# Two transformer blocks: mLSTM, attention, FFN; state-space, pooling, product-key layer

A Trainium2 kernel in Tile, and a series of changes to it. Each change is traced through the code, then its result is given.

The residual stream stays in SBUF as `xT` with 1024 features in eight slices of 128 partitions and 256 tokens along the free axis. `proj` takes a streamed weight slab split into a high and a low part by `prep`, and `mm3` accumulates three matmuls per slice in a PSUM tile, which `V` or `S` then evacuates. `residual` adds each projected slice to `xT`, writes the scaled high and low parts of the next input to `hH` and `hL`, and gathers the sum of squares from which `rstd_of` makes the normalisation factor. Between the blocks `xT` is itself normalised with `rstdf` and `pc("nf", k)`, by `rescale` inside the gate loop of the second block. Tiles come from pools with fixed slot counts; data dependences between engines are tracked from tile accesses, and `after` adds pure issue-order edges.

## The inputs

The reference program's inputs, by name, type and shape:

~~~text
x: float32 [1, 256, 1024]
c: float32 [1, 1024]
positions: int32 [1, 256]
ada_w: float32 [1, 1024, 6144]
ada_b: float32 [1, 6144]
norm1_g: float32 [1, 1024]
norm2_g: float32 [1, 1024]
normf_g: float32 [1024]
w_in: float32 [1, 1024, 5640]
b_in: float32 [1, 5640]
conv_w: float32 [1, 4, 1024]
conv_b: float32 [1, 1024]
m_norm_g: float32 [1, 512]
p_mlstm: float32 [1, 512, 1024]
p_moba: float32 [1, 512, 1024]
w_out: float32 [1, 1024, 1024]
w_gate: float32 [1, 1024, 2816]
w_up: float32 [1, 1024, 2816]
w_down: float32 [1, 2816, 1024]
c_2: float32 [1, 1024]
w_ada_2: float32 [1, 1024, 6144]
b_ada_2: float32 [1, 6144]
norm_mix_2: float32 [1, 1024]
norm_ffn_2: float32 [1, 1024]
w_in_2: float32 [1, 1024, 3088]
pool_w_2: float32 [1, 4, 128, 128]
pool_b_2: float32 [1, 4, 128]
pool_scale_2: float32 [1, 4, 128]
conv_w_2: float32 [1, 4, 1536]
conv_b_2: float32 [1, 1536]
dt_bias_2: float32 [1, 16]
a_log_2: float32 [1, 16]
d_skip_2: float32 [1, 16]
ssd_norm_2: float32 [1, 1024]
w_out_2: float32 [1, 1536, 1024]
w_query_2: float32 [1, 1024, 2048]
sub_keys1_2: float32 [1, 8, 128, 128]
sub_keys2_2: float32 [1, 8, 128, 128]
expert_down_2: float32 [1, 16384, 1024]
expert_up_2: float32 [1, 16384, 1024]
norm_final_2: float32 [1024]
~~~

## The kernel

This version passes the check below. Parts that the changes do not touch are left out, as marked.

~~~python
from contextlib import ExitStack
import numpy as np
import concourse.bass as bass
import concourse.tile as tile
from concourse import mybir
from concourse._compat import with_exitstack
F32 = mybir.dt.float32
F32R = mybir.dt.float32r
BF = mybir.dt.bfloat16
F16 = mybir.dt.float16
I32 = mybir.dt.int32
U32 = mybir.dt.uint32
AF = mybir.ActivationFunctionType
OP = mybir.AluOpType
AX = mybir.AxisListType
P = 128
T = 256
TE = T + 2
D = 1024
KD = 8
NF = 22
BIG = 1.0e30
TWO_PI = 6.283185307179586
MAGIC = 12582912.0
PI_F = 3.1415925
GSC = 32768.0
PRM = [
# ... lines 28 to 32 left out
PO = {}
# ... lines 34 to 37 left out
NPRM = _o
CST = [("ident", 128), ("iota", 128), ("invf", 1), ("half_pi", 1)]
CS1 = [("mA", 256), ("tri", 128), ("selr", 512), ("sel4", 512), ("selt", 128), ("rotT", 128)]
CS3 = [("mB", 128), ("invc", 64)]
CO = {}
NCST = []
# ... lines 44 to 49 left out
MIX = list(range(12))
WO2 = [(a, f) for f in MIX for a in range(3)] + [(a, f) for a in range(3, 8) for f in MIX]
@with_exitstack
def two_block_kernel(ctx, tc, I, out, dbg=None):
    nc = tc.nc
    V, S, G, PE = nc.vector, nc.scalar, nc.gpsimd, nc.tensor
    const = ctx.enter_context(tc.tile_pool(name="const", bufs=1))
    ppool = ctx.enter_context(tc.tile_pool(name="pp", bufs=3, space=bass.MemoryType.PSUM))
    spool = ctx.enter_context(tc.tile_pool(name="sp", bufs=5, space=bass.MemoryType.PSUM))
    rawp = ctx.enter_context(tc.tile_pool(name="raw", bufs=4))
    hip = ctx.enter_context(tc.tile_pool(name="hi", bufs=3))
    lop = ctx.enter_context(tc.tile_pool(name="lo", bufs=3))
    hpool = ctx.enter_context(tc.tile_pool(name="hp", bufs=1))
    front = ctx.enter_context(ExitStack())
    smallp = front.enter_context(tc.tile_pool(name="small", bufs=2))
    adap = front.enter_context(tc.tile_pool(name="ada", bufs=2))
    ring = [0]
    def rawt():
        ring[0] += 1
        if ring[0] % 3 == 0 and "back" not in cur:
            return adap.tile([P, 1024], F32, name="ada")
        return rawp.tile([P, 1024], F32, name="raw")
    cur = {}
    tab = {"pre": None, "ops": []}
    def after(ins, prev):
        tc.add_manual_dep(ins.ins, prev.ins.name, mybir.DependencyInfo(
            mybir.DependencyClass.NoSync, mybir.DependencyReason.DATA), reason="issue order")
    def table(name):
        p = S.preload_act_table_set(name)
        for o in tab["ops"] or [tab["pre"]]:
            if o is not None:
                after(p, o)
        tab["pre"], tab["ops"] = p, []
    def lnexp():
        table("natural_log_exp_and_others")
    def silu_set():
        table("silu_and_others")
    def act(*a, **k):
        i = S.activation(*a, **k)
        after(i, tab["pre"])
        tab["ops"].append(i)
        return i
    def pp():
        return ppool.tile([P, 512], F32, name="pp")
    def sp():
        return spool.tile([P, 512], F32, name="sp")
    prm = const.tile([P, NPRM], F32, name="prm")
    cst = [const.tile([P, NCST[0]], F32, name="cst"), None, None]
    xT = const.tile([P, KD, T], F32, name="xT")
    hH = hpool.tile([P, KD, TE], F32R, name="hH")
    hL = hpool.tile([P, KD, TE], F32R, name="hL")
    cur["crow"] = crow = smallp.tile([P, D], F32, name="crow", bufs=1)
    mod = const.tile([P, 96], F32, name="mod")
    gs = const.tile([P, 4, KD], F32, name="gs")
    ones = const.tile([P, P], F32, name="ones")
    def dma(dst, src):
        tc.keep_in_program_order(nc.sync.dma_start(dst, src))
    p1 = ExitStack()
    q1 = p1.enter_context(tc.tile_pool(name="q1", bufs=1))
    smo = q1.tile([P, 4, T], F32, name="smo")
    vm = q1.tile([P, 2, 512], F32, name="vm")
# ... lines 111 to 117 left out
    eps = const.tile([P, 1], F32, name="eps")
    V.memset(eps, 1e-6)
    eps2 = const.tile([P, 1], F32, name="eps2")
    V.memset(eps2, 1e-12)
    def pc(n, i=0, w=1):
        o, _ = PO[n]
        return prm[:, o + i:o + i + w]
    def cs_(n):
        t, o, w = CO[n]
        return cst[t][:, o:o + w]
# ... lines 128 to 130 left out
    def ada_list(w, ms, kind="g"):
        return [(kind[(i * KD + k) % len(kind)], I["ada%d" % w][m, k], (w, m, k)) for i, m in enumerate(ms) for k in range(KD)]
    def w_items(name, n, mix=(), lo=0):
        at = {}
        for j, a in enumerate(mix):
            at.setdefault(lo + (j * (n - lo)) // len(mix), []).append(a)
        for i in range(n):
            items.append(("w", I[name][i], None))
            items.extend(at.get(i, []))
    late = []
    def front_ada(k):
        if k < KD:
            items.append(("d", I["ada1"][1, k], (1, 1, k)))
            items.append(("g" if k else "d", I["ada1"][0, k], (1, 0, k)))
# ... lines 145 to 160 left out
    LA = 2 if 1 else 3
    st = {"pos": 0, "prep": 0}
    held = {}
    def prep(pos):
# ... lines 165 to 168 left out
        while st["prep"] < min(upto, len(items)):
# ... lines 170 to 173 left out
            elif kind == "w":
                raw = rawt()
                dma(raw, ap)
                hi = hip.tile([P, 1024], F32R, name="hi")
                lo = lop.tile([P, 1024], F32R, name="lo")
# ... lines 179 to 197 left out
        def rest():
            if kind == "g":
                S.activation(raw, raw, AF.Copy, accum_out=mod[:, o:o + 1])
            if k == KD - 1 and (w, m) not in ((1, 0), (1, 1)):
                V.tensor_tensor(mod[:, o - 7:o + 1], mod[:, o - 7:o + 1], pc("ab%d" % w, m * 8, 8), OP.add)
# ... lines 203 to 208 left out
    def flush():
        while pending:
            pending.pop(0)()
    def ada_run():
        while st["pos"] < len(items) and items[st["pos"]][0] != "w":
            i = st["pos"]
            prep(i)
            flush()
            if items[i][0] != "c":
                do_ada(items[i][0], held.pop(i), items[i][2])
            st["pos"] += 1
    def nxt():
        flush()
        ada_run()
        i = st["pos"]
        prep(i)
        st["pos"] += 1
        return held.pop(i)
    def mcol(w, m, k):
        o = (w - 1) * 48 + m * 8 + k
        return mod[:, o:o + 1]
    def mm3(ps, lh, ll, rh, rl, start, stop):
        m = PE.matmul(ps, lh, rh, start=start, stop=False)
        PE.matmul(ps, lh, rl, start=False, stop=False)
        PE.matmul(ps, ll, rh, start=False, stop=stop)
        return m
    cur["h"] = (hH, hL, T)
    def proj(ps):
        hi, lo = nxt()
        mH, mL, n = cur["h"]
        for k in range(KD):
            b = slice(k * P, (k + 1) * P)
            m = mm3(ps[:, :n], hi[:, b], lo[:, b], mH[:, k, :n], mL[:, k, :n], k == 0, k == KD - 1)
            if k == 0 and lag["wait"]:
                lag["wait"] -= 1
                if lag["wait"] == 0:
                    after(m, lag["mm"])
    lag = {"wait": 0}
    gens = []
    def tick():
        if gens:
            try:
                next(gens[0])
            except StopIteration:
                gens.pop(0)
    def drain_gens():
        while gens:
            tick()
    def rstd_of(ps, n, name, bias=None, pool=None):
        pool = pool or smallp
        l = pool.tile([P, T], F32, name="lnt", bufs=1)
        act(l, ps, AF.Ln, bias=eps if bias is None else bias, scale=1.0 / n)
        r = pool.tile([P, T], F32, name=name, bufs=1)
        act(r, l, AF.Exp, scale=-0.5)
        cur["lnt"] = l
        return r
    def sumsq_mm(ps, sq, k, n):
        PE.matmul(ps, ones, sq, start=(k == 0), stop=(k == n - 1))
    def square(src, scale=None):
        sq = smallp.tile([P, T], F32, name="sq", bufs=3)
        if scale is None:
            S.activation(sq, src, AF.Square)
        else:
            S.activation(sq, src, AF.Square, scale=scale)
        return sq
    def make_gs(i, w, msc, gname):
        V.scalar_tensor_tensor(gs[:, i], mod[:, (w - 1) * 48 + msc * 8:][:, :8], 1.0, pc(gname, 0, 8), OP.add, OP.mult)
    def mod_tile(dH, dL, rstd, i, w, msh, k, pool=None, split=False):
        t = (pool or smallp).tile([P, T], F32, name="mt", bufs=3)
# ... lines 278 to 287 left out
    def modulate(dH, dL, rstd, i, w, msh, pool=None):
        for k in range(KD):
            mod_tile(dH, dL, rstd, i, w, msh, k, pool, True)
        cur["h"] = (dH, dL, T)
    def residual(emit, w, m, gi, wsh, msh, dH, dL, scale=None, plain=False, post=None, wait=2):
        acc = smallp.tile([P, T], F32, name="acc", bufs=1)
        accp = smallp.tile([P, T], F32, name="accp", bufs=1) if plain else None
        o_ = sp()
        sh = mod[:, (wsh - 1) * 48 + msh * 8:][:, :8].unsqueeze(2).to_broadcast([P, KD, 2])
        S.activation(dH[:, :, T:], sh, AF.Copy)
        V.tensor_tensor(dL[:, :, T:], sh, dH[:, :, T:].bitcast(F32), OP.subtract)
        for e in range(8):
            ps = cur["ob"][e] if e in cur.get("ob", {}) else pp()
            emit(ps, e)
            g = gs[:, gi, e:e + 1]
            src = ps[:, :T]
            if post is not None:
                src = smallp.tile([P, T], F32, name="mt", bufs=3)
                V.tensor_tensor(src, ps[:, :T], post, OP.mult)
            V.scalar_tensor_tensor(xT[:, e], src, mcol(w, m, e), xT[:, e], OP.mult, OP.add)
            S.activation(dH[:, e, :T], xT[:, e], AF.Copy, scale=g)
            V.scalar_tensor_tensor(dL[:, e, :T], xT[:, e], g, dH[:, e, :T].bitcast(F32), OP.mult, OP.subtract)
            sq = square(xT[:, e], None if scale is None else scale[:, e:e + 1])
            if e == 0:
                V.tensor_copy(acc, sq)
            elif e < 7:
                V.tensor_tensor(acc, acc, sq, OP.add)
            else:
                PE.matmul(o_[:, :T], ones, acc, start=True, stop=False)
                lag["mm"] = PE.matmul(o_[:, :T], ones, sq, start=False, stop=True)
                lag["wait"] = wait
            if plain:
                sq = square(xT[:, e])
                if e == 0:
                    V.tensor_copy(accp, sq)
                else:
                    V.tensor_tensor(accp, accp, sq, OP.add)
        cur["h"] = (dH, dL, TE)
        return o_, accp
# ... lines 327 to 331 left out
    def load_bias_row(dst, ap):
        dma(dst, bass.AP(tensor=ap.tensor, offset=ap.offset, ap=[[0, P], [1, D]]))
    def late2():
        cur["c"] = adap.tile([P, D], F32, name="ada")
        load_bias_row(cur["c"], I["cr"][1:2])
    late.append(late2)
    with p1:
        w1 = p1.enter_context(tc.tile_pool(name="w1", bufs=2))
        cst[1] = q1.tile([P, NCST[1]], F32, name="cst1")
        posr = q1.tile([P, T], I32, name="posr")
        bv = q1.tile([P, D], F32, name="bv")
        wif = q1.tile([P, KD, 64], F32, name="wif")
        def late1():
            dma(cst[0], I["cst0"])
            pa = I["pos"]
            dma(posr, bass.AP(tensor=pa.tensor, offset=pa.offset, ap=[[0, P], [1, T]]))
            dma(wif, I["wif"])
            dma(cst[1], I["cst1"])
        late.insert(0, late1)
        sin_t = q1.tile([P, T], F32, name="sin_t")
        cos_t = q1.tile([P, T], F32, name="cos_t")
        sx = q1.tile([P, 512], F32, name="sx", tag="rt")
        for k in range(4):
# ... lines 355 to 357 left out
            else:
                sq = q1.tile([P, 512], F32, name="sx%d" % k, tag=("ro", "rin", "E")[k - 1])
# ... lines 360 to 373 left out
        nA = const.tile([16, 1], F32, name="nA")
# ... lines 375 to 385 left out
            def mv():
                for th in range(2):
                    tb = slice(th * P, th * P + P)
                    mm3(mvs[th], hH[:, k, tb], hL[:, k, tb], oh[:, 512:], ol[:, 512:], k == 0, k == KD - 1)
# ... lines 390 to 403 left out
        wifH = q1.tile([P, KD, 64], F32R, name="wifH")
        wifL = q1.tile([P, KD, 64], F32R, name="wifL")
# ... lines 406 to 410 left out
        li = q1.tile([4, T], F32, name="li")
        fp = q1.tile([4, T], F32, name="fp")
        S.activation(li, gp[0:4, :T], AF.Identity, bias=pc("bif")[0:4])
        S.activation(fp, gp[32:36, :T], AF.Identity, bias=pc("bif")[32:36])
        grow = q1.tile([4, T], F32, name="grow")
        Mrow = q1.tile([4, T], F32, name="Mrow")
        thr = q1.tile([4, T], F32, name="thr")
        Frow = q1.tile([4, T], F32, name="Frow")
        t4 = q1.tile([4, T], F32, name="t4")
        l4 = q1.tile([4, T], F32, name="l4")
# ... lines 421 to 424 left out
        o4 = q1.tile([4, T], F32, name="o4")
# ... lines 426 to 431 left out
        trig = q1.tile([P, 4, T], F32, name="trig", tag="ro")
# ... lines 433 to 453 left out
        zp = [q1.tile([P, 3 + T], F32, name="zp%d" % i) for i in range(4)]
        for z in zp:
            G.memset(z[:, 0:3], 0.0)
        qk = q1.tile([P, 8, T], F32, name="qk")
        def conv(z, wn, wi, acc, eng=V):
            eng.tensor_scalar(acc, z[:, 0:T], pc(wn, wi * 4), 0.0, op0=OP.mult, op1=OP.add)
            for j in range(1, 4):
                V.scalar_tensor_tensor(acc, z[:, j:j + T], pc(wn, wi * 4 + j), acc, OP.mult, OP.add)
        for i in range(8):
# ... lines 463 to 465 left out
            acc = w1.tile([P, T], F32, name="acc")
# ... lines 467 to 483 left out
        hm = q1.tile([P, 4, T], F32, name="hm")
        lnexp()
        def mlstm():
# ... lines 487 to 489 left out
            gcol = q1.tile([P, 2, 4], F32, name="gcol")
            V.tensor_copy(gcol, gcp[:, :8].rearrange("p (s h) -> p s h", s=2))
            E = q1.tile([P, 4, 384], F32, name="E")
# ... lines 493 to 520 left out
            da = w1.tile([P, T], F32, name="da", bufs=1)
            S.activation(da, dn[:, :T], AF.Abs)
            V.tensor_tensor(da, da, dn[:, T:], OP.max)
            rd = w1.tile([P, T], F32, name="rd", bufs=1)
# ... lines 525 to 536 left out
            for hp in range(2):
                rb = sp()
                for j in range(2):
                    h = 2 * hp + j
                    PE.matmul(rb[:, j * T:(j + 1) * T], selr[:, h * P:(h + 1) * P], rd, start=True, stop=True)
                rs = w1.tile([P, 512], F32, name="rs", bufs=3)
                S.activation(rs, rb, AF.Copy)
                V.tensor_tensor(hm[:, 2 * hp:2 * hp + 2].rearrange("p a b -> p (a b)"), nps[hp], rs, OP.mult)
                yield
            for hp in range(2):
                hv = hm[:, 2 * hp:2 * hp + 2].rearrange("p a b -> p (a b)")
                sq = w1.tile([P, 512], F32, name="sq5", tag="rs", bufs=3)
                S.activation(sq, hv, AF.Square)
                ms = sp()
                PE.matmul(ms, ones, sq, start=True, stop=True)
                ln = w1.tile([P, 512], F32, name="ln5", tag="rs", bufs=3)
                act(ln, ms, AF.Ln, scale=1.0 / P, bias=eps)
                act(ln, ln, AF.Exp, scale=-0.5)
                V.tensor_tensor(hv, hv, ln, OP.mult)
                yield
        gens.append(mlstm())
        rin = q1.tile([P, 8, T], F32, name="rin")
        ro = q1.tile([P, 8, T], F32, name="ro")
        cb = cos_t[:, None, :].to_broadcast([P, 2, T])
        sb_ = sin_t[:, None, :].to_broadcast([P, 2, T])
        def rope(i):
            ps = sp()
            PE.matmul(ps, cs_("rotT"), rin[:, i:i + 2].rearrange("p a t -> p (a t)"), start=True, stop=True)
            rt = w1.tile([P, 2, T], F32, name="rot", tag="rs", bufs=3)
            V.tensor_tensor(ro[:, i:i + 2], rin[:, i:i + 2], cb, OP.mult)
            V.tensor_tensor(rt, ps.rearrange("p (a t) -> p a t", a=2), sb_, OP.mult)
            V.tensor_tensor(ro[:, i:i + 2], ro[:, i:i + 2], rt, OP.add)
        for i in range(8):
            ps = pp()
            proj(ps)
            S.activation(rin[:, i], ps[:, :T], AF.Identity, bias=pc("baq" if i < 4 else "bak", i % 4))
            tick()
            if i % 2 == 0 and i:
                rope(i - 2)
        rope(6)
        va = q1.tile([P, 2, 512], F32, name="va")
        vproj(va, 512)
        drain_gens()
        ya = q1.tile([P, 2, 4, T], F32R, name="ya", tag="qk")
        yaH, yaL = ya[:, 0], ya[:, 1]
        identb = q1.tile([P, P], BF, name="identb")
        V.tensor_copy(identb, ident)
        trib = q1.tile([P, P], BF, name="trib")
        V.tensor_copy(trib, cs_("tri"))
        def moba():
            P1 = q1.tile([P, 8, T], F32, name="P1", tag="rin")
            P0 = q1.tile([P, 8, P], F32, name="P0", tag="rt")
            nm = q1.tile([P, 16], F32, name="nm")
            sm = q1.tile([P, 16], F32, name="sm")
            for tt in (1, 0):
                ns = (tt + 1) * P
                for c in range(4):
                    ps = sp()
                    rows = slice(64 * (c % 2), 64 * (c % 2) + 64)
                    for j in range(2):
                        r = 2 * (c // 2) + j
                        PE.matmul(ps[:, j * T:j * T + ns], ro[rows, r, tt * P:(tt + 1) * P], ro[rows, 4 + r, :ns], start=True, stop=False)
                        PE.matmul(ps[:, j * T + tt * P:j * T + ns], identb, trib, start=False, stop=True)
                    c0 = tt * 8 + c * 2
                    V.tensor_reduce(nm[:, c0:c0 + 2], ps.rearrange("p (g s) -> p g s", g=2)[:, :, :ns], AX.X, OP.max)
                    V.tensor_scalar(nm[:, c0:c0 + 2], nm[:, c0:c0 + 2], -0.125, None, op0=OP.mult)
                    for j in range(2):
                        h = 4 * (c // 2) + 2 * j + c % 2
                        dst = P1[:, h] if tt else P0[:, h]
                        act(dst, ps[:, j * T:j * T + ns], AF.Exp, scale=0.125, bias=nm[:, c0 + j:c0 + j + 1],
                            accum_out=sm[:, c0 + j:c0 + j + 1])
                    if c % 2:
                        yield
            rc = q1.tile([P, 16], F32, name="rc")
            V.reciprocal(rc, sm)
            def norm(hp):
                for h in (2 * hp, 2 * hp + 1):
                    for tt, Pt in enumerate((P0, P1)):
                        c = tt * 8 + 4 * (h // 4) + 2 * (h % 2) + h // 2 % 2
                        V.tensor_scalar(Pt[:, h], Pt[:, h], rc[:, c:c + 1], None, op0=OP.mult)
            norm(0)
            yield
            for hp in range(4):
                ptile = w1.tile([P, 2, 384], F32, name="PT")
                for j in range(2):
                    h = 2 * hp + j
                    tp = sp()
                    PE.transpose(tp[:, 0:P], P0[:, h], ident)
                    PE.transpose(tp[:, P:T], P1[:, h, 0:P], ident)
                    PE.transpose(tp[:, T:384], P1[:, h, P:T], ident)
                    S.activation(ptile[:, j], tp[:, :384], AF.Copy)
                if hp < 3:
                    norm(hp + 1)
                yield
                yp = sp()
                for j in range(2):
                    h = 2 * hp + j
                    PE.matmul(yp[64 * j:64 * j + 64, 0:T], va[:, 0, h * 64:h * 64 + 64], ptile[:, j, 0:T], start=True, stop=False)
                    PE.matmul(yp[64 * j:64 * j + 64, P:T], va[:, 1, h * 64:h * 64 + 64], ptile[:, j, T:], start=False, stop=True)
                S.activation(yaH[:, hp], yp[:, :T], AF.Copy)
                V.tensor_tensor(yaL[:, hp], yp[:, :T], yaH[:, hp].bitcast(F32), OP.subtract)
        gens.append(moba())
        sg = q1.tile([P, 8, 2, T], F32, name="sg")
        for ab in range(2):
            for i in range(8):
                ps = pp()
                proj(ps)
                S.activation(sg[:, i, ab], ps[:, :T], AF.Identity, bias=pc("bga" if ab == 0 else "bgb", i))
                tick()
        drain_gens()
# ... lines 647 to 651 left out
        ymH = q1.tile([P, 4, T], F32R, name="ymH", tag="vm")
        ymL = q1.tile([P, 4, T], F32R, name="ymL", tag="E")
        for h in range(4):
            V.scalar_tensor_tensor(hm[:, h], hm[:, h], pc("mng", h), smo[:, h], OP.mult, OP.mult)
            S.activation(ymH[:, h], hm[:, h], AF.Copy)
            V.tensor_tensor(ymL[:, h], hm[:, h], ymH[:, h].bitcast(F32), OP.subtract)
        act(sg, sg, AF.Sigmoid)
        mgH = q1.tile([P, 8, T], F32R, name="mgH", tag="rin")
        mgL = q1.tile([P, 8, T], F32R, name="mgL", tag="ro")
        nfe = const.tile([P, KD], F32, name="nfe")
        V.tensor_tensor(nfe, pc("nf", 0, 8), pc("nf", 0, 8), OP.mult)
        V.tensor_scalar(nfe, nfe, 1e-6, None, op0=OP.add)
        for e in range(8):
            ps = pp()
            hi, lo = nxt()
            for j, (yH, yL) in enumerate(((ymH, ymL), (yaH, yaL))):
                for k in range(4):
                    b = slice((j * 4 + k) * P, (j * 4 + k + 1) * P)
# ... lines 670 to 672 left out
        for e in range(8):
            S.activation(mgH[:, e], sg[:, e, 0], AF.Copy)
            V.tensor_tensor(mgL[:, e], sg[:, e, 0], mgH[:, e].bitcast(F32), OP.subtract)
        lnexp()
        act(nfe, nfe, AF.Ln)
        act(nfe, nfe, AF.Exp, scale=0.5)
        cur["h"] = (mgH, mgL, T)
        ada_run()
        flush()
        make_gs(1, 1, 4, "n2")
        o2, _ = residual(lambda ps, e: proj(ps), 1, 2, 1, 1, 3, hH, hL)
        r2 = rstd_of(o2[:, :T], D, "rstd")
    silu_set()
    with ExitStack() as p2:
        fpool = p2.enter_context(tc.tile_pool(name="ff", bufs=1))
        w2 = p2.enter_context(tc.tile_pool(name="w2", bufs=2))
        fH = fpool.tile([P, NF, T], F32R, name="fH")
        fL = fpool.tile([P, NF, T], F32R, name="fL")
        nH = fpool.tile([P, KD, T], F32R, name="nH")
        nL = fpool.tile([P, KD, T], F32R, name="nL")
        def prescaled(ps, rstd, name, pool):
            t = pool.tile([P, T], F32, name=name)
            c = pool.tile([P, 1], F32, name=name + "c")
            V.tensor_copy(c, ps[:, T:T + 1])
            V.tensor_tensor(t, ps[:, :T], rstd, OP.mult)
            return t, c
        for f in range(NF):
# ... lines 700 to 702 left out
            proj(pu)
            s_ = w2.tile([P, T], F32, name="fs")
            fv = w2.tile([P, T], F32, name="fv")
            if f < 4:
                t, c = prescaled(pg, r2, "tg", w2)
                act(s_, t, AF.Silu, bias=c)
                t, c = prescaled(pu, r2, "tu", w2)
# ... lines 710 to 712 left out
                V.tensor_tensor(fv, s_, pu[:, :T], OP.mult)
            if f == 1:
                modulate(nH, nL, r2, 1, 1, 3)
                cur["h"] = (hH, hL, TE)
            if f == 4 - 1:
                cur["h"] = (nH, nL, T)
            S.activation(fH[:, f], fv, AF.Copy)
            V.tensor_tensor(fL[:, f], fv, fH[:, f].bitcast(F32), OP.subtract)
        lnexp()
        def down(ps, e):
            for f in range(NF):
                b = e * NF + f
                if b % 8 == 0:
                    cur["s"] = nxt()
                hi, lo = cur["s"]
                c = slice((b % 8) * P, (b % 8 + 1) * P)
                mm3(ps[:, :T], hi[:, c], lo[:, c], fH[:, f], fL[:, f], f == 0, f == NF - 1)
        ada_run()
        flush()
        make_gs(2, 2, 1, "nmix")
        V.tensor_tensor(gs[:, 2], gs[:, 2], pc("nf", 0, 8), OP.mult)
        o2, accp = residual(down, 1, 5, 2, 2, 0, hH, hL, scale=nfe, plain=True, wait=2)
        rb = rstd_of(o2[:, :T], D, "rstd", eps2)
        o3 = sp()
        PE.matmul(o3[:, :T], ones, accp, start=True, stop=True)
        rstdf = rstd_of(o3[:, :T], D, "rstdf")
    if dbg is not None:
        dma(dbg, xT)
    with ExitStack() as p3:
        q3 = p3.enter_context(tc.tile_pool(name="q3", bufs=1))
        w3 = p3.enter_context(tc.tile_pool(name="w3", bufs=2))
        cst[2] = q3.tile([P, NCST[2]], F32, name="cst2")
        G.dma_start(cst[2], I["cst2"])
        wdt = q3.tile([P, KD, 16], F32, name="wdt")
        G.dma_start(wdt, I["wdt"])
        plw = q3.tile([P, 4, P], F32, name="plw")
        G.dma_start(plw, I["plw"])
        wdtH = q3.tile([P, KD, 16], F32R, name="wdtH")
        wdtL = q3.tile([P, KD, 16], F32R, name="wdtL")
        S.activation(wdtH, wdt, AF.Copy)
        V.tensor_tensor(wdtL, wdt, wdtH.bitcast(F32), OP.subtract)
        nH = q3.tile([P, KD, T], F32R, name="nH")
        nL = q3.tile([P, KD, T], F32R, name="nL")
        mixP = q3.tile([P, 4, 2, T], F32R, name="mixP")
        zp = [q3.tile([P, 3 + T], F32, name="yp%d" % i) for i in range(3)]
        for z in zp:
            G.memset(z[:, 0:3], 0.0)
        up = [q3.tile([P, 16 + T], F32, name="up%d" % i) for i in range(4)]
# ... lines 761 to 763 left out
        for k in range(KD):
            mm3(dp[0:16, :TE], wdtH[:, k], wdtL[:, k], hH[:, k], hL[:, k], k == 0, k == KD - 1)
        dt = q3.tile([16, T], F32, name="dt")
        da_ = q3.tile([16, T], F32, name="da_")
        ea = q3.tile([16, T], F32, name="ea")
        Arow = q3.tile([16, T], F32, name="Arow")
        dc = q3.tile([16, 1], F32, name="dc")
        V.tensor_tensor(dc, dp[0:16, T:T + 1], pc("dtb")[0:16], OP.add)
        V.tensor_tensor(dt, dp[0:16, :T], rb[0:16], OP.mult)
        S.activation(dt, dt, AF.Identity, bias=dc)
        S.activation(ea, dt, AF.Abs)
        act(ea, ea, AF.Exp, scale=-1.0)
        act(ea, ea, AF.Ln, bias=1.0)
        V.scalar_tensor_tensor(dt, dt, 0.0, ea, OP.max, OP.add)
        V.tensor_scalar(da_, dt, nA, -1.0, op0=OP.mult, op1=OP.mult)
        o16 = q3.tile([16, T], F32, name="o16", tag="ea")
        V.memset(o16, 1.0)
        V.tensor_tensor_scan(Arow, o16, da_, 0.0, OP.mult, OP.add)
        xc = q3.tile([P, 12, T], F32, name="xc")
        cols = q3.tile([P, 2, 2, 16], F32, name="cols")
        xtok = q3.tile([P, 2, D], F32, name="xtok")
        cbT = q3.tile([P, 2, 384], F32, name="cbT")
        ArH = q3.tile([16, 384], F32R, name="ArH")
        ArL = q3.tile([16, 384], F32R, name="ArL")
        id16 = q3.tile([16, 16], F32R, name="id16")
        S.activation(id16, ident[0:16, 0:16], AF.Copy)
        identb = q3.tile([P, P], BF, name="identb")
        V.tensor_copy(identb, ident)
        trib = q3.tile([P, P], BF, name="trib")
        V.tensor_copy(trib, cs_("mB"))
        yv = q3.tile([P, 8, T], F32, name="yv")
        M = q3.tile([P, 16, 384], F32, name="M")
        zc = [0]
        def xtile(i):
            ps = pp()
            proj(ps)
            z = zp[zc[0] % 3]
            zc[0] += 1
            if cur["h"][2] == TE:
                c = w3.tile([P, 1], F32, name="zc")
                V.tensor_copy(c, ps[:, T:T + 1])
                V.tensor_tensor(z[:, 3:], ps[:, :T], rb, OP.mult)
                S.activation(z[:, 3:], z[:, 3:], AF.Identity, bias=c)
            else:
                S.activation(z[:, 3:], ps[:, :T], AF.Copy)
            conv(z, "cw2", i, xc[:, i], V if i in (6, 7) else G)
        def xsilu(i):
            act(xc[:, i], xc[:, i], AF.Silu, bias=pc("cb2", i))
        cp = sp()
        for a, src in enumerate((dt, Arow)):
            for sb in range(2):
                c0 = (a * 2 + sb) * 16
                PE.matmul(cp[:, c0:c0 + 16], src[:, sb * P:(sb + 1) * P], ident[0:16, 0:16], start=True, stop=True)
        V.tensor_copy(cols, cp[:, :64].rearrange("p (a s h) -> p a s h", a=2, s=2))
        V.tensor_scalar(cols[:, 1], cols[:, 1], -1.0, None, op0=OP.mult)
        S.activation(ArH[:, :T], Arow, AF.Copy)
        V.tensor_tensor(ArL[:, :T], Arow, ArH[:, :T].bitcast(F32), OP.subtract)
        S.activation(ArH[:, T:], Arow[:, P:], AF.Copy)
        V.tensor_tensor(ArL[:, T:], Arow[:, P:], ArH[:, T:].bitcast(F32), OP.subtract)
        for i in (8, 9, 10, 11):
            xtile(i)
            if i == 10:
                modulate(nH, nL, rb, 2, 2, 0)
            for h in range(4 * i - 32, 4 * i - 28):
                ab = sp()
                se = id16[:, h:h + 1].to_broadcast([16, P])
                PE.matmul(ab[:, :384], se, ArH, start=True, stop=False, skip_group_check=True)
                PE.matmul(ab[:, :384], se, ArL, start=False, stop=False, skip_group_check=True)
                PE.matmul(ab[:, :P], identb, trib, start=False, stop=False, skip_group_check=True)
                PE.matmul(ab[:, T:384], identb, trib, start=False, stop=True, skip_group_check=True)
                act(M[:, h, :T], ab[:, :T], AF.Exp, bias=cols[:, 1, 0, h:h + 1])
                act(M[:, h, T:], ab[:, T:384], AF.Exp, bias=cols[:, 1, 1, h:h + 1])
        def ytr(hp):
            ps = sp()
            for sb in range(2):
                PE.transpose(ps[:, sb * P:(sb + 1) * P], xc[:, hp, sb * P:(sb + 1) * P], ident)
            V.tensor_tensor(xtok[:, :, hp * P:(hp + 1) * P].rearrange("p s (h c) -> p s h c", h=2),
                            ps[:, :T].rearrange("p (s h c) -> p s h c", s=2, h=2),
                            cols[:, 0, :, 2 * hp:2 * hp + 2].unsqueeze(3).to_broadcast([P, 2, 2, 64]), OP.mult)
        def ymix(hp):
            yp = sp()
            for j in range(2):
                h = 2 * hp + j
                PE.matmul(yp[64 * j:64 * j + 64, :T], xtok[:, 0, h * 64:h * 64 + 64], M[:, h, 0:T], start=True, stop=False)
            for j in range(2):
                h = 2 * hp + j
                PE.matmul(yp[64 * j:64 * j + 64, P:T], xtok[:, 1, h * 64:h * 64 + 64], M[:, h, T:], start=False, stop=True)
            cur["y"] = V.scalar_tensor_tensor(yv[:, hp], xc[:, hp], pc("dsk", hp), yp[:, :T], OP.mult, OP.add)
        silu_set()
        for i in (8, 9, 10, 11):
            xsilu(i)
        for g in range(2):
            ps = sp()
            PE.matmul(ps[:, :T], xc[:, 8 + g, :P], xc[:, 10 + g], start=True, stop=True)
            PE.matmul(ps[:, T:384], xc[:, 8 + g, P:], xc[:, 10 + g, P:], start=True, stop=True)
            S.activation(cbT[:, g], ps[:, :384], AF.Copy)
        for i in range(8):
            xtile(i)
            xsilu(i)
            m = M[:, 2 * i:2 * i + 2]
            G.tensor_tensor(m, m, cbT[:, i // 4:i // 4 + 1].to_broadcast([P, 2, 384]), OP.mult)
            if i > 0:
                ytr(i - 1)
            if i > 1:
                ymix(i - 2)
        def poolg(i):
            u = up[i]
            w = 2 << i
            prev = u
            for lv in range(i + 1):
                s_ = w3.tile([P, 16 + T], F32, name="win%d" % lv)
                lo_ = (2 << lv) - 1
                sh = 1 << lv
                V.tensor_tensor(s_[:, lo_:], prev[:, lo_:], prev[:, lo_ - sh:16 + T - sh], OP.add)
                prev = s_
            mx = w3.tile([P, T], F32, name="mx")
            V.scalar_tensor_tensor(mx[:, 16:], prev[:, 32:], 1.0 / w, u[:, 32:], OP.mult, OP.subtract)
            V.tensor_tensor(mx[:, :16], prev[:, 16:32], cs_("invc")[:, i * 16:(i + 1) * 16], OP.mult)
            V.tensor_tensor(mx[:, :16], mx[:, :16], u[:, 16:32], OP.subtract)
            return mx
        def pool_out(i, mx):
            pl = sp()
            PE.matmul(pl[:, :T], plw[:, i], mx, start=True, stop=True)
            V.tensor_scalar(pv[:, i], pl[:, :T], pc("poolb", i), pc("pools", i), op0=OP.add, op1=OP.mult)
        pv = q3.tile([P, 4, T], F32, name="pv")
        def rescale(k, prev):
            after(V.scalar_tensor_tensor(xT[:, k], xT[:, k], pc("nf", k), rstdf, OP.mult, OP.mult), prev)
        for i in range(4):
            ps = pp()
            proj(ps)
            S.activation(up[i][:, 16:], ps[:, :T], AF.Copy)
            if i == 0:
                ytr(7)
                ymix(6)
            if i == 1:
                ymix(7)
                mixS = q3.tile([P, 8, 2, T], F32R, name="mixS", tag="M")
            pool_out(i, poolg(i))
        nps = sp()
        ya_ = smallp.tile([P, T], F32, name="accp", bufs=1)
        for i in range(8):
            ps = pp()
            proj(ps)
            sz = w3.tile([P, T], F32, name="sz")
            act(sz, ps[:, :T], AF.Silu)
            rescale(i, V.tensor_tensor(yv[:, i], yv[:, i], sz, OP.mult))
            sq = square(yv[:, i])
            S.activation(mixS[:, i, 0], yv[:, i], AF.Copy, scale=pc("ssdn", i))
            V.scalar_tensor_tensor(mixS[:, i, 1], yv[:, i], pc("ssdn", i), mixS[:, i, 0].bitcast(F32), OP.mult, OP.subtract)
            if i == 0:
                V.tensor_copy(ya_, sq)
# ... lines 915 to 921 left out
        srt = w3.tile([P, T], F32, name="srt", bufs=1)
        act(srt, cur["lnt"], AF.Exp, scale=0.5)
        for i in range(4):
            (G if i % 2 else V).tensor_tensor(pv[:, i], pv[:, i], srt, OP.mult)
            S.activation(mixP[:, i, 0], pv[:, i], AF.Copy)
            V.tensor_tensor(mixP[:, i, 1], pv[:, i], mixP[:, i, 0].bitcast(F32), OP.subtract)
        ob = {}
        def out2(ps, e):
# ... lines 930 to 943 left out
                c = slice((b % 8) * P, (b % 8 + 1) * P)
                m_ = mixS[:, f] if f < 8 else mixP[:, f - 8]
                mm3(ob["ps"][a][:, :T], hi[:, c], lo[:, c], m_[:, 0], m_[:, 1], f == 0, f == 11)
        ada_run()
        flush()
        make_gs(3, 2, 4, "nffn")
        o2, _ = residual(out2, 2, 2, 3, 2, 3, hH, hL, post=rs3)
    front.close()
    cur["back"] = True
    wp = ctx.enter_context(tc.tile_pool(name="wp", bufs=1))
    W = [wp.tile([P, 64, T], F32, name="W0"), None]
    i1d = wp.tile([P, T, 2], F16, name="i1d")
    i2d = wp.tile([P, T, 2], F16, name="i2d")
    gd = [wp.tile([P, T, 2], F16, name="gd%d" % j) for j in range(2)]
    iob = wp.tile([P, P], F16, name="iob")
    V.tensor_copy(iob, cs_("iota"))
    def dblock(n2):
        ps = pp()
        proj(ps)
        act(W[n2 // 64][:, n2 % 64], ps[:, :T], AF.Gelu)
    with ExitStack() as p4:
        q4 = p4.enter_context(tc.tile_pool(name="q4", bufs=1))
        w4 = p4.enter_context(tc.tile_pool(name="w4", bufs=1))
        keys = q4.tile([P, 2, 8, P], F32, name="keys")
        G.dma_start(keys, I["keys"])
        qT = q4.tile([P, 16, T], F32, name="qT")
        se = [[q4.tile([P, P], F32, name="se%d%d" % (tt, hf)) for hf in range(2)] for tt in range(2)]
        gat = [q4.tile([P, 8, 16], F32, name="gat%d" % tt) for tt in range(2)]
        def topk(hq, tt):
            tb = slice(tt * P, (tt + 1) * P)
            hs = slice(4 * hq, 4 * hq + 4)
            vv, xx = [], []
            for hf in range(2):
                s_ = w4.tile([P, 4, P], F32, name="s%d" % hf)
                ps = sp()
                for j in range(4):
                    h = hq * 4 + j
                    PE.matmul(ps[:, j * P:(j + 1) * P], qT[:, 2 * h + hf, tb], keys[:, hf, h], start=True, stop=True)
                S.activation(s_, ps.rearrange("p (a b) -> p a b", a=4), AF.Copy)
                v = w4.tile([P, 4, 16], F32, name="v%d" % hf)
                x = w4.tile([P, 4, 16], U32, name="x%d" % hf)
# ... lines 985 to 991 left out
                xf = w4.tile([P, 4, 16], F16, name="xf%d" % hf)
# ... lines 993 to 995 left out
            cand = w4.tile([P, 4, 16, 16], F32, name="cand")
            V.tensor_tensor(cand, vv[0].unsqueeze(3).to_broadcast([P, 4, 16, 16]),
                            vv[1][:, :, None, :].to_broadcast([P, 4, 16, 16]), OP.add)
            yield
            ts_ = w4.tile([P, 4, 16], F32, name="ts_")
            po = w4.tile([P, 4, 16], U32, name="po")
# ... lines 1002 to 1009 left out
            for hf in range(2):
                ju = w4.tile([P, 64], U32, name="ju")
# ... lines 1012 to 1016 left out
                jf = w4.tile([P, 64, 2], F16, name="jf")
                V.tensor_copy(jf, ju.unsqueeze(2).to_broadcast([P, 64, 2]))
                eq = w4.tile([P, 64, 8, 2], F16, name="eq")
                V.tensor_tensor(eq, jf[:, :, None, :].to_broadcast([P, 64, 8, 2]),
                                iob[:, 0:16].rearrange("p (n d) -> p n d", d=2)[:, None].to_broadcast([P, 64, 8, 2]), OP.is_equal)
                e4 = eq.rearrange("p (h k) n d -> p h k (n d)", h=4)
# ... lines 1023 to 1028 left out
            su = w4.tile([P, 4], F32, name="su")
# ... lines 1030 to 1033 left out
            if hq == 1:
# ... lines 1035 to 1039 left out
                gr = w4.tile([P, P], F32, name="gr")
# ... lines 1041 to 1046 left out
        nH = q4.tile([P, KD, T], F32R, name="nH")
        nL = q4.tile([P, KD, T], F32R, name="nL")
        for i in range(16):
            ps = pp()
            proj(ps)
            if i < 4:
                c = w4.tile([P, 1], F32, name="qc", bufs=2)
# ... lines 1054 to 1075 left out
    wp1 = ctx.enter_context(tc.tile_pool(name="wp1", bufs=1))
    W[1] = wp1.tile([P, 64, T], F32, name="W1")
    q5 = ctx.enter_context(tc.tile_pool(name="q5", bufs=2))
    GT = 8
    def gstage(hf):
        for g0 in range(0, T, GT):
            tsl = slice(g0, g0 + GT)
            A = q5.tile([P, GT, 64, 2], F16, name="A")
# ... lines 1084 to 1086 left out
            B = q5.tile([P, 2, GT, 32, 2], F16, name="B")
# ... lines 1088 to 1101 left out
    def wsplit(n2):
        src = W[n2 // 64][:, n2 % 64:n2 % 64 + 4]
        out = []
        for j in range(2):
            if n2 == 0:
                wH, wL = (q5.tile([P, 2, T], F32R, name="w" + t, tag=t) for t in "AB")
            elif j == 0:
                wHL = hpool.tile([P, 2, 4, T], F32R, name="wHL", tag="hH" if n2 % 8 == 0 else "hL")
# ... lines 1110 to 1134 left out
        def sigmoid():
            for j in range(8):
                b = slice(j * P, (j + 1) * P)
                after(V.reciprocal(e[:, b], e[:, b]), cur["lo"])
                yield
            V.tensor_tensor(c, c, e, OP.mult)
        gens.append(sigmoid())
    late.append(late3)
    def umm(j, hl, w, n2, prev=None):
        (hi, lo), (wH, wL) = hl, w[n2 % 4]
        b = slice(j * P, (j + 1) * P)
        o = oacc[j // 2][:, (j % 2) * T:(j % 2 + 1) * T]
        first = n2 == 0 and j % 2 == 0
        last = n2 == 127 and j % 2 == 1
        m = PE.matmul(o, hi[:, b], wH, start=first, stop=False, skip_group_check=True)
        if prev is not None:
            after(m, prev)
        PE.matmul(o, hi[:, b], wL, start=False, stop=False, skip_group_check=True)
        return PE.matmul(o, lo[:, b], wH, start=False, stop=last, skip_group_check=True)
    NLAST = 2
# ... lines 1155 to 1193 left out
    lf = q5.tile([P, T], F32, name="lf", tag="B")
    act(lf, fs[:, :T], AF.Ln, bias=eps, scale=1.0 / D)
    rf = q5.tile([P, T], F32, name="rf", tag="B")
# ... lines 1197 to 1200 left out
def _layout(inputs):
    f = np.float32
    a = {k: np.asarray(v) for k, v in inputs.items()}
    def cols(v):
        return np.asarray(v).reshape(-1, P).T
    def slabs(w):
        k, n = w.shape
        return np.ascontiguousarray(w.reshape(k // P, P, n // P, P).transpose(2, 1, 0, 3))
    prm = np.zeros((P, NPRM), f)
    def put(n, v):
        o, w = PO[n]
        prm[:v.shape[0], o:o + w] = v
    win = a["w_in"][0]
    b_in = a["b_in"][0]
    M = 512
# ... lines 1216 to 1242 left out
    def cput(n, v):
        t, o, w = CO[n]
        cst[t][:v.shape[0], o:o + w] = v
# ... lines 1246 to 1253 left out
    cput("invf", np.tile(f(10000.0) ** (-half), 4)[:, None].astype(f))
# ... lines 1255 to 1271 left out
    def ada(w):
        return np.ascontiguousarray(w.reshape(D, 6, KD, P).transpose(1, 2, 3, 0))
    def vslab(w):
        return w.reshape(4, 2, P, 512).transpose(0, 2, 1, 3)
    def full(w):
        return slabs(w).reshape(-1, P, 1024)
    def flat(w, order=None):
        b = slabs(w).transpose(0, 2, 1, 3)
        b = b.reshape(-1, P, P) if order is None else np.stack([b[e, f] for e, f in order])
        return np.ascontiguousarray(b.reshape(-1, 8, P, P).transpose(0, 2, 1, 3)).reshape(-1, P, 1024)
# ... lines 1282 to 1298 left out
    C = np.ascontiguousarray
# ... lines 1300 to 1313 left out
def _trace(nc, arrays, debug=False):
    I = {}
    for name, v in arrays.items():
        I[name] = nc.dram_tensor("in_" + name, v.shape, mybir.dt.from_np(v.dtype), kind="ExternalInput").ap()
    out = nc.dram_tensor("out_0", (P, KD, T), F32, kind="ExternalOutput").ap()
    dbg = nc.dram_tensor("dbg_0", (P, KD, T), F32, kind="ExternalOutput").ap() if debug else None
    with tile.TileContext(nc, schedule_with_timeline_sim=True) as tc:
        two_block_kernel(tc, I, out, dbg)
def kernel(**inputs):
    import concourse.bacc as _bacc
    from concourse.bass_utils import run_bass_kernel_spmd as _run
    arrays = _layout(inputs)
    nc = _bacc.Bacc("TRN2", target_bir_lowering=False, num_devices=1)
    _trace(nc, arrays)
    r = _run(nc, [{"in_" + k: v for k, v in arrays.items()}], core_ids=[0])
    got = r.results[0]["out_0"]
    return np.ascontiguousarray(got.transpose(2, 1, 0)).reshape(1, T, D)
~~~

## The check

Each version is built for the chip and then run in the instruction-level simulator with its race detector on. The run must end, and the outputs must be finite and agree with the reference within bounds. A version can fail by a data race (a PSUM bank conflict among them), a semaphore race, a deadlock, NaN or inf, wrong values, a read of memory that it has not written, or a refusal by the build. The simulator fills memory that was never written with NaN and refuses most reads of bytes that still belong to an earlier tile. Tile gives a tile its slot at its first write; tiles of one tag take their slots in the order in which the code first writes them, while other ready work may be reordered; a deadlock over slots is found when the kernel is built.

## Change 1, to the kernel above

~~~diff
--- before.py
+++ after.py
@@ -922,7 +922,7 @@
         srt = w3.tile([P, T], F32, name="srt", bufs=1)
         act(srt, cur["lnt"], AF.Exp, scale=0.5)
         for i in range(4):
-            (G if i % 2 else V).tensor_tensor(pv[:, i], pv[:, i], srt, OP.mult)
+            G.tensor_tensor(pv[:, i], pv[:, i], srt, OP.mult)
             S.activation(mixP[:, i, 0], pv[:, i], AF.Copy)
             V.tensor_tensor(mixP[:, i, 1], pv[:, i], mixP[:, i, 0].bitcast(F32), OP.subtract)
         ob = {}
@@ -944,6 +944,8 @@
                 c = slice((b % 8) * P, (b % 8 + 1) * P)
                 m_ = mixS[:, f] if f < 8 else mixP[:, f - 8]
                 mm3(ob["ps"][a][:, :T], hi[:, c], lo[:, c], m_[:, 0], m_[:, 1], f == 0, f == 11)
+        for k in range(KD):
+            V.scalar_tensor_tensor(xT[:, k], xT[:, k], pc("nf", k), rstdf, OP.mult, OP.mult)
         ada_run()
         flush()
         make_gs(3, 2, 4, "nffn")
~~~

The change issues all four multiplies of `pv[:, i]` by `srt` from `G` and adds, after `out2`, a loop that multiplies each `xT[:, k]` by `pc("nf", k)` and `rstdf`. Two things are to be checked: whether `pv` and `srt` lie in memory that `G` can reach, and whether each `xT[:, k]` receives the factors `pc("nf", k)` and `rstdf` exactly once before `residual` reads it.

`pv` is a tile of `q3` and `srt` a tile of `w3`; both pools are opened without a `space` argument, so both tiles lie in SBUF. `pool_out` lets `V` read the PSUM tile `pl` and write `pv`, and `G` meets only `pv` and `srt`. The Trainium skill's page "GPSIMD Engine Reference" gives that engine no PSUM access, and none of the three operands needs it. The first place holds.

`rescale(i, V.tensor_tensor(yv[:, i], yv[:, i], sz, OP.mult))` still stands in its `for i in range(8)` loop, and `rescale` multiplies `xT[:, k]` in place by `pc("nf", k)` and `rstdf`. With `KD = 8` it covers slices 0 to 7 once. The added `for k in range(KD)` issues the same in-place multiply on the same eight slices, still ahead of `residual(out2, ...)`.

Each slice therefore enters `residual` as x times nf squared times `rstdf` squared, where one factor of each belongs. The mixer output is added to that, and `hH`, `hL` and the sum of squares are built from the wrong stream.

Verdict: it gives wrong values.

Result: the version gave wrong values.

~~~text
output 0 (1, 256, 1024): relative error 2.381e-01 (under 2e-2 is asked for); farthest at (0, 96, 484): 81.69808959960938 for -58.34568405151367
~~~

## Change 2, to the kernel above

~~~diff
--- before.py
+++ after.py
@@ -611,9 +611,8 @@
             V.reciprocal(rc, sm)
             def norm(hp):
                 for h in (2 * hp, 2 * hp + 1):
-                    for tt, Pt in enumerate((P0, P1)):
-                        c = tt * 8 + 4 * (h // 4) + 2 * (h % 2) + h // 2 % 2
-                        V.tensor_scalar(Pt[:, h], Pt[:, h], rc[:, c:c + 1], None, op0=OP.mult)
+                    V.tensor_scalar(P0[:, h], P0[:, h], rc[:, h:h + 1], None, op0=OP.mult)
+                    V.tensor_scalar(P1[:, h], P1[:, h], rc[:, 8 + h:9 + h], None, op0=OP.mult)
             norm(0)
             yield
             for hp in range(4):
~~~

The change makes `norm` scale `P0[:, h]` and `P1[:, h]` by columns `h` and `8 + h` of `rc` in place of the computed column `c`. Two things are to be checked: whether column `h` within each group of eight in `sm` holds the exponential sum of head `h`, and whether the first eight columns belong to `P0` and the last eight to `P1`.

The score loop puts the sum for `c` and `j` in column `c0 + j`, that is `tt * 8 + c * 2 + j`, and the head it serves is `h = 4 * (c // 2) + 2 * j + c % 2`. For `c = 0` the two columns 0 and 1 belong to heads 0 and 2; for `c = 1` columns 2 and 3 belong to heads 1 and 3. For `c = 2` and `c = 3`, columns 4 to 7 belong to heads 4, 6, 5 and 7. Column `h` is head `h`'s own only for 0, 3, 4 and 7, so the first place breaks.

`dst = P1[:, h] if tt else P0[:, h]` goes with `c0 = tt * 8 + c * 2`, so columns 0 to 7 belong to `P0` and 8 to 15 to `P1`. The second place holds.

`V.reciprocal(rc, sm)` keeps the column order. `norm` now divides head 1 by the sum of head 2 and head 2 by that of head 1, and likewise heads 5 and 6, in both tiles. Those rows no longer sum to one, and `ptile` carries them into `yaH` and `yaL`.

Verdict: it gives wrong values.

Result: the version gave wrong values.

~~~text
output 0 (1, 256, 1024): relative error 3.017e-01 (under 2e-2 is asked for); farthest at (0, 216, 130): 146.95191955566406 for 11.353378295898438
~~~

## Change 3, to the kernel above

~~~diff
--- before.py
+++ after.py
@@ -766,7 +766,9 @@
         dt = q3.tile([16, T], F32, name="dt")
         da_ = q3.tile([16, T], F32, name="da_")
         ea = q3.tile([16, T], F32, name="ea")
-        Arow = q3.tile([16, T], F32, name="Arow")
+        Arow32 = q3.tile([32, T], F32, name="Arow")
+        V.memset(Arow32, 0.0)
+        Arow = Arow32[0:16]
         dc = q3.tile([16, 1], F32, name="dc")
         V.tensor_tensor(dc, dp[0:16, T:T + 1], pc("dtb")[0:16], OP.add)
         V.tensor_tensor(dt, dp[0:16, :T], rb[0:16], OP.mult)
@@ -783,10 +785,10 @@
         cols = q3.tile([P, 2, 2, 16], F32, name="cols")
         xtok = q3.tile([P, 2, D], F32, name="xtok")
         cbT = q3.tile([P, 2, 384], F32, name="cbT")
-        ArH = q3.tile([16, 384], F32R, name="ArH")
-        ArL = q3.tile([16, 384], F32R, name="ArL")
-        id16 = q3.tile([16, 16], F32R, name="id16")
-        S.activation(id16, ident[0:16, 0:16], AF.Copy)
+        ArS = q3.tile([48, 384], F32R, name="ArS")
+        id16 = q3.tile([48, 16], F32R, name="id16")
+        S.activation(id16[0:32], ident[0:32, 0:16], AF.Copy)
+        S.activation(id16[32:48], ident[0:16, 0:16], AF.Copy)
         identb = q3.tile([P, P], BF, name="identb")
         V.tensor_copy(identb, ident)
         trib = q3.tile([P, P], BF, name="trib")
@@ -816,19 +818,18 @@
                 PE.matmul(cp[:, c0:c0 + 16], src[:, sb * P:(sb + 1) * P], ident[0:16, 0:16], start=True, stop=True)
         V.tensor_copy(cols, cp[:, :64].rearrange("p (a s h) -> p a s h", a=2, s=2))
         V.tensor_scalar(cols[:, 1], cols[:, 1], -1.0, None, op0=OP.mult)
-        S.activation(ArH[:, :T], Arow, AF.Copy)
-        V.tensor_tensor(ArL[:, :T], Arow, ArH[:, :T].bitcast(F32), OP.subtract)
-        S.activation(ArH[:, T:], Arow[:, P:], AF.Copy)
-        V.tensor_tensor(ArL[:, T:], Arow[:, P:], ArH[:, T:].bitcast(F32), OP.subtract)
+        S.activation(ArS[0:32, :T], Arow32, AF.Copy)
+        V.tensor_tensor(ArS[32:48, :T], Arow, ArS[0:16, :T].bitcast(F32), OP.subtract)
+        S.activation(ArS[0:32, T:], Arow32[:, P:], AF.Copy)
+        V.tensor_tensor(ArS[32:48, T:], Arow[:, P:], ArS[0:16, T:].bitcast(F32), OP.subtract)
         for i in (8, 9, 10, 11):
             xtile(i)
             if i == 10:
                 modulate(nH, nL, rb, 2, 2, 0)
             for h in range(4 * i - 32, 4 * i - 28):
                 ab = sp()
-                se = id16[:, h:h + 1].to_broadcast([16, P])
-                PE.matmul(ab[:, :384], se, ArH, start=True, stop=False, skip_group_check=True)
-                PE.matmul(ab[:, :384], se, ArL, start=False, stop=False, skip_group_check=True)
+                se = id16[:, h:h + 1].to_broadcast([48, P])
+                PE.matmul(ab[:, :384], se, ArS, start=True, stop=False, skip_group_check=True)
                 PE.matmul(ab[:, :P], identb, trib, start=False, stop=False, skip_group_check=True)
                 PE.matmul(ab[:, T:384], identb, trib, start=False, stop=True, skip_group_check=True)
                 act(M[:, h, :T], ab[:, :T], AF.Exp, bias=cols[:, 1, 0, h:h + 1])
~~~

The change stacks the high and low parts of `Arow` in one 48-partition tile `ArS`, widens `id16` to match, and replaces two matmuls per head with one. Two things are to be checked: whether partitions 16 to 31 of `ArS` and `id16` are written and add nothing to `ab`, and whether rows 32 to 47 of both tiles pair each head with its own low part.

`V.memset(Arow32, 0.0)` fills 32 partitions, and the scan then writes only `Arow`, rows 0 to 15. `S.activation(ArS[0:32, :T], Arow32, AF.Copy)` and its partner for columns `T:` copy all 32 rows, so rows 16 to 31 of `ArS` are written zeros. `id16[0:32]` comes from `ident[0:32, 0:16]`, whose rows 16 to 31 are off the diagonal and zero. These rows are defined and add nothing.

Rows 32 to 47 of `ArS` receive `Arow` minus `ArS[0:16]` for columns 0 to 255 and 256 to 383, so every row of the tile is full. Rows 32 to 47 of `id16` repeat the 16 by 16 identity. Column `h` thus picks rows `h` and `32 + h`, the high and low parts of one head, and one contraction over 48 rows yields their sum.

Both SBUF inputs of each subtraction start at partition 0, so the different-quadrant case on the Trainium skill's page "VectorE: DVE Perf Modes" does not arise; in that page's model an output that starts in another quadrant at most makes the instruction wait for earlier ones. The single matmul keeps `start=True` over all 384 columns, and the two mask matmuls add to them.

Verdict: it passes the check.

Result: the version passed the check.

## Change 4, to the kernel above

~~~diff
--- before.py
+++ after.py
@@ -703,7 +703,7 @@
             proj(pu)
             s_ = w2.tile([P, T], F32, name="fs")
             fv = w2.tile([P, T], F32, name="fv")
-            if f < 4:
+            if f < 2:
                 t, c = prescaled(pg, r2, "tg", w2)
                 act(s_, t, AF.Silu, bias=c)
                 t, c = prescaled(pu, r2, "tu", w2)
@@ -713,9 +713,6 @@
                 V.tensor_tensor(fv, s_, pu[:, :T], OP.mult)
             if f == 1:
                 modulate(nH, nL, r2, 1, 1, 3)
-                cur["h"] = (hH, hL, TE)
-            if f == 4 - 1:
-                cur["h"] = (nH, nL, T)
             S.activation(fH[:, f], fv, AF.Copy)
             V.tensor_tensor(fL[:, f], fv, fH[:, f].bitcast(F32), OP.subtract)
         lnexp()
~~~

The change applies `prescaled` only for `f < 2` and lets projections use `nH` and `nL` from `f == 2`, directly after `modulate`. Two things are to be checked: whether `cur["h"]` names the unmodulated pair exactly for those `f` that take the `prescaled` branch, and whether the earlier need for `nH` and `nL` leaves an issue order in which every tile can get its slot.

The preceding `residual` leaves `cur["h"] = (dH, dL, TE)`, here `hH` and `hL` with 258 columns, and the projections for `f = 0` and `f = 1` use that pair. Column `T` of their PSUM tiles holds the projected shift that `prescaled` copies, and these are the two values of `f` that now take that branch. `modulate(nH, nL, r2, 1, 1, 3)` runs at the end of `f == 1` and its last line sets `cur["h"] = (dH, dL, T)`. From `f = 2` on the input is already scaled and shifted, and the other branch multiplies by `pu[:, :T]` directly. The two switches fall at the same `f`.

The `modulate` call stays where it was, so `nH` and `nL` get their first writes at the same point of the code, ahead of every projection that reads them. It takes `r2`, which is made before the loop, and no result of `f = 2` or later. The matmuls of `f = 2` wait for `modulate`, while nothing in `modulate` waits for them. `tg` and `tu` are allocated twice instead of four times from `bufs=2`, so no slot circle closes.

Verdict: it passes the check.

Result: the version passed the check.

## Change 5, to the kernel above

~~~diff
--- before.py
+++ after.py
@@ -886,8 +886,6 @@
             PE.matmul(pl[:, :T], plw[:, i], mx, start=True, stop=True)
             V.tensor_scalar(pv[:, i], pl[:, :T], pc("poolb", i), pc("pools", i), op0=OP.add, op1=OP.mult)
         pv = q3.tile([P, 4, T], F32, name="pv")
-        def rescale(k, prev):
-            after(V.scalar_tensor_tensor(xT[:, k], xT[:, k], pc("nf", k), rstdf, OP.mult, OP.mult), prev)
         for i in range(4):
             ps = pp()
             proj(ps)
@@ -906,7 +904,7 @@
             proj(ps)
             sz = w3.tile([P, T], F32, name="sz")
             act(sz, ps[:, :T], AF.Silu)
-            rescale(i, V.tensor_tensor(yv[:, i], yv[:, i], sz, OP.mult))
+            V.tensor_tensor(yv[:, i], yv[:, i], sz, OP.mult)
             sq = square(yv[:, i])
             S.activation(mixS[:, i, 0], yv[:, i], AF.Copy, scale=pc("ssdn", i))
             V.scalar_tensor_tensor(mixS[:, i, 1], yv[:, i], pc("ssdn", i), mixS[:, i, 0].bitcast(F32), OP.mult, OP.subtract)
~~~

The change deletes `rescale` and its call, leaving the multiply of `yv[:, i]` by `sz` as a plain statement in the loop. Two things are to be checked: whether the product in `yv[:, i]` is complete before `square` and the `mixS` writes read it, and whether `xT` carries the factors `pc("nf", k)` and `rstdf` when the following `residual` adds to it.

`V.tensor_tensor(yv[:, i], yv[:, i], sz, OP.mult)` writes `yv[:, i]`, and `square(yv[:, i])`, the `S.activation` into `mixS[:, i, 0]` and the `V` instruction into `mixS[:, i, 1]` read it. These are tracked read-after-write dependences on one tile. The deleted `after` was a `NoSync` edge that placed only the `xT` multiply behind this product; no reader of `yv` relied on it. The first place holds.

`rescale` was called for `i` from 0 to 7 and multiplied each `xT[:, k]` by `pc("nf", k)` and `rstdf`. The diff removes the function and its call and adds no other multiply. The mixer inputs do not expose this, because `gs[:, 2]` already contains `pc("nf", 0, 8)` and `rb` is computed from the sum of squares scaled by `nfe`.

`residual(out2, ...)` then executes `V.scalar_tensor_tensor(xT[:, e], src, mcol(w, m, e), xT[:, e], OP.mult, OP.add)` on the raw output of the first block. The mixer result is added to a stream lacking both factors in all eight slices, and `hH`, `hL` and the later layers inherit it.

Verdict: it gives wrong values.

Result: the version gave wrong values.

~~~text
output 0 (1, 256, 1024): relative error 8.627e-01 (under 2e-2 is asked for); farthest at (0, 88, 821): -174.63265991210938 for -4.7503767013549805
~~~

## Change 6, to the kernel above

~~~diff
--- before.py
+++ after.py
@@ -906,7 +906,7 @@
             proj(ps)
             sz = w3.tile([P, T], F32, name="sz")
             act(sz, ps[:, :T], AF.Silu)
-            rescale(i, V.tensor_tensor(yv[:, i], yv[:, i], sz, OP.mult))
+            V.tensor_tensor(yv[:, i], yv[:, i], sz, OP.mult)
             sq = square(yv[:, i])
             S.activation(mixS[:, i, 0], yv[:, i], AF.Copy, scale=pc("ssdn", i))
             V.scalar_tensor_tensor(mixS[:, i, 1], yv[:, i], pc("ssdn", i), mixS[:, i, 0].bitcast(F32), OP.mult, OP.subtract)
@@ -922,7 +922,7 @@
         srt = w3.tile([P, T], F32, name="srt", bufs=1)
         act(srt, cur["lnt"], AF.Exp, scale=0.5)
         for i in range(4):
-            (G if i % 2 else V).tensor_tensor(pv[:, i], pv[:, i], srt, OP.mult)
+            G.tensor_tensor(pv[:, i], pv[:, i], srt, OP.mult)
             S.activation(mixP[:, i, 0], pv[:, i], AF.Copy)
             V.tensor_tensor(mixP[:, i, 1], pv[:, i], mixP[:, i, 0].bitcast(F32), OP.subtract)
         ob = {}
@@ -944,6 +944,8 @@
                 c = slice((b % 8) * P, (b % 8 + 1) * P)
                 m_ = mixS[:, f] if f < 8 else mixP[:, f - 8]
                 mm3(ob["ps"][a][:, :T], hi[:, c], lo[:, c], m_[:, 0], m_[:, 1], f == 0, f == 11)
+        for k in range(KD):
+            V.scalar_tensor_tensor(xT[:, k], xT[:, k], pc("nf", k), rstdf, OP.mult, OP.mult)
         ada_run()
         flush()
         make_gs(3, 2, 4, "nffn")
~~~

The change moves the multiply of `xT` by `pc("nf", k)` and `rstdf` from the `sz` loop to a loop after `out2`, and issues all `pv` by `srt` multiplies from `G`. Two things are to be checked: whether each `xT[:, k]` is scaled exactly once, with `rstdf` still valid, before `residual` reads it, and whether `G` can reach `pv` and `srt`.

The call of `rescale` leaves the `sz` loop, so the function remains defined but never issues its instruction. The new `for k in range(KD)` issues that multiply for slices 0 to 7, once each. It stands after the definition of `out2`, whose body runs only when `residual` calls it, and before `residual(out2, ...)` reads `xT[:, e]`. Tracked dependences put each multiply after the earlier readers of its slice and before that read. `rstdf` is made once, in a `smallp` slot under its own name, and `smallp` lives until `front.close()`, which follows `residual`. Every slice gets both factors exactly once.

`pv` belongs to `q3` and `srt` to `w3`, pools without a `space` argument, hence SBUF. The PSUM tile `pl` is read by `V` in `pool_out`, never by `G`. The Trainium skill's page "GPSIMD Engine Reference" excludes that engine from PSUM, which no operand here needs, and the kernel already issued two of these multiplies from `G`, so all four multiplies are legal. The `S` copy into `mixP[:, i, 0]` and the `V` subtraction into `mixP[:, i, 1]` read `pv[:, i]` through tracked dependences on the `G` write.

Verdict: it passes the check.

Result: the version passed the check.
